# A change to a kernel

A Trainium2 kernel in raw Bass. Each change is traced through the code before it is run; then its result is given, and at the end why.

## The inputs

From the reference program:

~~~python
D_MODEL = 1024
BATCH = 1
SEQ = 256
DEPTH = 1
PLE_DIM = 256
D_POOL = 512
POOL_WINDOWS = (2, 4, 8, 16)
N_POOL_GROUPS = len(POOL_WINDOWS)
POOL_GROUP = D_POOL // N_POOL_GROUPS
D_ATTN = D_MODEL - D_POOL
N_HEADS = 8
HEAD_DIM = D_ATTN // N_HEADS
MOBA_BLOCK = 256
MOBA_TOPK = 3
Q_CHUNK = 32
NUM_BUCKETS = 32
MAX_DISTANCE = 128
D_FF = 2816
CONV_WIDTH = 3
EPS = 1e-6
D_IN = D_POOL + 3 * D_ATTN
DEPTH_2 = 2
CONV_WIDTH_2 = 512
CONV_K = 3
SWA_HEADS = 8
SWA_KV_HEADS = 2
SWA_HEAD_DIM = 64
WINDOW = 128
SWA_BLOCK = 128
GLA_HEADS = 4
GLA_DK = 64
GLA_DV = 128
GLA_GATE_RANK = 16
GLA_GATE_TAU = 16.0
GLA_CHUNK = 64
MLA_HEADS = 4
MLA_Q_RANK = 256
MLA_KV_RANK = 128
MLA_NOPE = 64
MLA_ROPE = 32
MLA_V = 128
MLA_BLOCK = 128
ROPE_THETA = 10000.0
D_FF_2 = ((-(-8 * D_MODEL // 3) + 255) // 256) * 256
ALPHA = (2.0 * DEPTH_2) ** 0.25
BETA = (8.0 * DEPTH_2) ** -0.25
LN_EPS = 1e-5
RMS_EPS = 1e-6
N_EVEN = (DEPTH_2 + 1) // 2
N_ODD = DEPTH_2 // 2
EVEN_IN = sum(EVEN_SPLITS)
def setup_inputs(seed=0):
    out = dict(first_inputs(seed))
    for name, value in second_inputs(seed + 1).items():
        if name != "x":
            out[name + "_2"] = value
    return out
def setup_inputs(seed=0):
    import zlib
    import numpy as np
    out = dict(_drawn_inputs(seed))
    spreads = {}
    factors = {'conv_b': 3.52,
     'ev_sinks_2': 8.0,
     'od_gla_w_gate_2': 3.902,
     'od_gla_b_gate_2': 8.0,
     'od_gla_norm_g_2': 8.0,
     'od_mla_q_norm_g_2': 8.0,
     'od_mla_kv_norm_g_2': 8.0}
    for name, (base, spread) in spreads.items():
        noise = np.random.default_rng([zlib.crc32(name.encode()), seed]).standard_normal(out[name].shape)
        drawn = base * np.exp(spread * noise) if base else spread * noise
        out[name] = __import__('jax').numpy.asarray(drawn.astype(out[name].dtype))
    for name, factor in factors.items():
        out[name] = (out[name] * factor).astype(out[name].dtype)
    return out
~~~

## The kernel

This version passes the check below. Parts that the changes do not touch are left out, as marked.

~~~python
from contextlib import ExitStack
import math
import numpy as np
import concourse.bass as bass
from concourse import mybir
F32 = mybir.dt.float32
F32R = mybir.dt.float32r
U8 = mybir.dt.uint8
ALU = mybir.AluOpType
ACT = mybir.ActivationFunctionType
AX_X = mybir.AxisListType.X
P = 128
SEQ = 256
D = 1024
NCH = D // P
# ... lines 16 to 23 left out
MLA_H, MLA_QK = 4, 96
NEG = -1e30
UNIT = 1024
SLOTS = 6
# ... lines 28 to 47 left out
LEVELS = (0, 1, 2, 4, 8, 16, 32, 64)
class Cursor:
    def __init__(self):
        self.n, self.turn, self.per = 0, None, 0
    def at(self, more=0):
# ... lines 53 to 59 left out
class Chain:
    def __init__(self, eng, sem):
        self.eng, self.sem, self.count = eng, sem, Cursor()
    def done(self, ins):
        self.count.n += 1
        return ins.then_inc(self.sem, 1)
    def settle(self):
        self.eng.wait_ge(self.sem, self.count.at())
def build(nc, d, out):
    with ExitStack() as ctx:
# ... lines 70 to 82 left out
        sq = sb("sq", [P, NCH, SEQ])
        proj = sb("proj", [P, 16, SEQ])
# ... lines 85 to 90 left out
        bias = sb("bias", [P, HEADS, 384])
        logit = sb("logit", [P, 2, 384])
        probT = sb("probT", [P, 2, 384])
        stat = sb("stat", [P, 2, 8])
        work = sb("work", [P, 17, SEQ])
        vec = sb("vec", [P, N_VEC])
        ident = sb("ident", [P, P])
        flip = sb("flip", [P, P])
        mean_w = sb("mean_w", [P, 3, P])
        wpool = sb("wpool", [P, 4, P])
        w_gate = sb("w_gate", [16, 256])
        rel = sb("rel", [BUCKETS + 1, HEADS])
        invc = sb("invc", [P, 4, 16])
        masks = sb("masks", [P, 2, 384])
        rope = sb("rope", [P, SEQ])
        gmask = sb("gmask", [P, len(LEVELS), P], U8)
        scan0 = sb("scan0", [P, SEQ])
        pt = sb("pt", [P, 2, SEQ])
        ps = ctx.enter_context(nc.psum_tensor("ps", [P, 8, 512], F32))
        scratch = nc.dram_tensor("bias_rows", (HEADS, 384), F32, kind="Internal")
        gmask_f = proj[:, 12:16, :].rearrange("p a b -> p (a b)").rearrange("p (l k) -> p l k", l=len(LEVELS))
        skew = y
        strip = work[0:BUCKETS + 1, 15:17, 0:192]
        table = work[0:HEADS, 13:15, 0:192]
        pads = work[:, 0:13, :].rearrange("p a b -> p (a b)")[:, 0:12 * (16 + SEQ)] \
            .rearrange("p (k c t) -> p k c t", k=3, c=4)
        u_pad, pad_b, pad_c = pads[:, 0], pads[:, 1], pads[:, 2]
        h_hi, h_lo = mix_hi[:, 0:2, :], mix_lo[:, 0:2, :]
        p_hi, p_lo = mix_hi[:, 2:4, :], mix_lo[:, 2:4, :]
        h_fp, gate, conv, gate_n = (proj[:, i:i + 2, :] for i in (0, 2, 4, 6))
        flat = work[:, :, :].rearrange("p a b -> p (a b)")
        att = flat[:, 0:1024].rearrange("p (a b) -> p a b", a=2)
# ... lines 123 to 129 stand in the diff
        mk = wide[:, 1024:2048].rearrange("p (h t) -> p h t", h=4)
        mv = wide[:, 2048:3072].rearrange("p (t n) -> p t n", t=2)
        swa_k = y[:, 0, :]
        gla_o = proj[:, 12:16, :].rearrange("p (a c) t -> p a (c t)", a=2)
        names = """vec_loaded consts_loaded late_loaded pool_const table_ready table_copied table_stored skew_loaded
            flip_done bias_copied split_hi_done split_done units_done sq_ready sq_summed mean_done stat_done var_ready tok_rinv_ready spread_done
            x_ready norm_hi operand_ready acc_free z_ready centred evac
            pooled pool_mixed mix_ready scores_done logits_done shift_ready probs_done probs_scaled
            probT_done probT_copied heads_done conv_done gate_act h_ready scaled
            p_hi_done p_split sig_done gate_z gate_zb softplus_done decay_ready decay_exp decayed
            level_done level_kept cross_kept gla_out gla_sq gla_copied
            mla_sq mla_normed rinv_ready mla_hi mla_split rope_done mla_evac
            act_step dve_step result_ready acc_done pool_step gate_summed rinv_copied out_stored""".split()
        S = {n: sem(n) for n in names}
        raw_loaded = [sem(f"raw_loaded_{s}") for s in range(SLOTS)]
        EV_IN, EV_EVEN, EV_ODD = 0, 14, 14 + 19
        x_loaded = [sem(f"x_loaded_{i}") for i in range(4)]
        POOL_CONSTS = 8
        level_bank = (0, 2, 6, 0, 2, 6, 6, 0)
        STATISTICS = (2, 2, 2, 2, 2, 2, 4, 8, 2, 2)
        def bank(b, a=0, n=512):
            return ps[:, b, a:a + n]
        def chunk(b, c):
            return ps[:, b, c * SEQ:c * SEQ + SEQ]
        def acc(c):
            return chunk(c // 2, c % 2)
        def pair(t, i):
            return t[:, 2 * i:2 * i + 2, :]
        def bank2(b):
            return ps[:, b, :].rearrange("p (c t) -> p c t", c=2)
        def vcol(name, c, n=1):
            at = VEC[name] + c
            return vec[:, at:at + n]
        def fp(ap):
            return ap.bitcast(F32)
        def over(ap, n):
            return ap.unsqueeze(1).to_broadcast([ap.shape[0], n, ap.shape[1]])
        def halves(t, m):
            v = t.rearrange("p (g r) -> p g r", r=2 * m)
            return v[:, :, 0:m], v[:, :, m:2 * m]
# ... lines 170 to 174 left out
        def _(sp):
# ... lines 176 to 183 left out
            with sp.Fori(1, rounds) as r:
                at = [sp.snap(r * SLOTS + s) for s in range(SLOTS)]
                for s in range(SLOTS):
                    sp.wait_ge(S["split_done"], r * SLOTS + (s - SLOTS + 1))
                    sp.dma_start(raw[:, s, :], d["stream"][bass.ds(at[s], 1)].rearrange("a p n -> p (a n)")
# ... lines 189 to 196 left out
        consts = [("rel", rel[:]), ("strip", strip), ("ident", ident[:]), ("flip", flip[:]), ("invc", invc[:])]
        late_consts = [("wpool", wpool[:]), ("masks", masks[:]), ("p", pt[:]), ("rope", rope[:]), ("gmask", gmask_f),
                       ("scan0", scan0[:]), ("w_gate", w_gate[:])]
        @block.gpsimd
        def _(pool):
            def inverse_root(i):
                n = STATISTICS[i]
                pool.wait_ge(S["var_ready"], i + 1)
                m = pool.tensor_tensor(tok_rinv[:, 0:n], tok_var[:, 0:n], minus_half[:, 0:n], ALU.pow)
                if i == 2:
                    m.then_inc(S["pool_step"], 1)
                    pool.wait_ge(S["pool_step"], 1)
                    m = pool.tensor_copy(tok_ffn[:], tok_rinv[:, 0:2])
                if i == 3:
                    m.then_inc(S["pool_step"], 1)
                    pool.wait_ge(S["pool_step"], 2)
                    m = pool.tensor_tensor(tok_rinv[:, 0:2], tok_rinv[:, 0:2], tok_ffn[:], ALU.mult)
                m.then_inc(S["tok_rinv_ready"], 1)
            pool.memset(mean_w[:, 0, :], 1.0 / D).then_inc(S["pool_const"], 1)
            pool.memset(mean_w[:, 1, :], 1.0 / 256).then_inc(S["pool_const"], 1)
            pool.memset(mean_w[:, 2, :], 1.0 / 128).then_inc(S["pool_const"], 1)
            pool.memset(minus_half[:], -0.5).then_inc(S["pool_const"], 1)
            pool.memset(pad_b[:, :, 0:16], 0.0).then_inc(S["pool_const"], 1)
            pool.memset(pad_c[:, :, 0:16], 0.0).then_inc(S["pool_const"], 1)
            pool.memset(u_pad[:, :, 0:16], 0.0).then_inc(S["pool_const"], 1)
            inverse_root(0)
            pool.wait_ge(S["table_copied"], 1)
            pool.dma_start(scratch.ap().rearrange("h (a b) -> h a b", a=2), table).then_inc(S["table_stored"], 16)
            pool.wait_ge(S["table_stored"], 16)
            pool.dma_start(skew[:], bass.AP(scratch, 0, [[1, P], [384, HEADS], [1, SEQ]])
                           ).then_inc(S["skew_loaded"], 16)
            pool.wait_ge(S["late_loaded"], 16 * len(late_consts))
# ... lines 229 to 234 stand in the diff
                if i > 2:
                    pool.wait_ge(S["decay_exp"], i - 2)
                m, g = LEVELS[min(i, 7)], gdd[:, i % 2, :]
                bl, br = halves(gb, m)
                dl, dr = halves(g, m)
                ref = bl[:, :, m - 1:m].to_broadcast(list(bl.shape))
                b, dd = quarters(gb), quarters(g)
                if i < 7:
                    pool.tensor_tensor(dl, ref, bl, ALU.subtract).then_inc(S["pool_step"], 1)
                    pool.tensor_tensor(dr, br, ref, ALU.subtract).then_inc(S["decay_ready"], 1)
                elif i == 7:
                    pool.tensor_tensor(dl, ref, bl, ALU.subtract).then_inc(S["pool_step"], 1)
                    pool.tensor_copy(dr, br).then_inc(S["decay_ready"], 1)
# ... lines 248 to 254 stand in the diff
                                       ).then_inc(S["pool_step"], 1)
                    pool.tensor_copy(dd[2], b[2]).then_inc(S["pool_step"], 1)
                    pool.tensor_tensor(dd[3], b[3], b[2][:, :, 63:64].to_broadcast(list(b[0].shape)), ALU.add
                                       ).then_inc(S["decay_ready"], 1)
                if i == inverse_root_at:
                    inverse_root(6)
            for i in range(7, len(STATISTICS)):
                inverse_root(i)
        @block.tensor
        def _(pe):
            unit, sq_count, hidden, head_count = Cursor(), Cursor(), Cursor(), Cursor()
            def take():
                pe.wait_ge(S["split_done"], unit.at(1))
                return unit.n % SLOTS
            def given(last):
                last.then_inc(S["units_done"], 1)
                unit.n += 1
            def three(o, wh, wl, xh, xl, start, stop, **kw):
                pe.matmul(o, wh, xh, start=start, stop=False, **kw)
                pe.matmul(o, wh, xl, start=False, stop=False, **kw)
                return pe.matmul(o, wl, xh, start=False, stop=stop, **kw)
            def first_chunks(o, p, operand):
                slots = (unit.n % SLOTS, (unit.n + 1) % SLOTS)
                for part in (((0,), (1,)) if operand == 0 else ((0, 1),)):
                    pe.wait_ge(S["split_done"], unit.at(part[-1] + 1))
                    for k in range(NCH):
                        if k % 2 == 0:
                            pe.wait_ge(S["norm_hi"], 4 * operand + k // 2 + 1)
                        w = slice(k * P, k * P + P)
                        for i in part:
                            s, dst = slots[i], (o, p)[i]
                            pe.matmul(dst, w_hi[:, s, w], op_hi[:, k, :], start=k == 0, stop=False)
                            pe.matmul(dst, w_lo[:, s, w], op_hi[:, k, :], start=False, stop=False)
                for k in range(NCH):
                    if k % 2 == 0:
                        pe.wait_ge(S["operand_ready"], 4 * operand + k // 2 + 1)
                    w = slice(k * P, k * P + P)
                    m = [pe.matmul(dst, w_hi[:, s, w], op_lo[:, k, :], start=False, stop=k == NCH - 1)
                         for dst, s in zip((o, p), slots)]
                for last in m:
                    given(last)
            def out_chunk(o):
                s = take()
                for k in range(NCH):
                    w = slice(k * P, k * P + P)
                    m = three(o, w_hi[:, s, w], w_lo[:, s, w], op_hi[:, k, :], op_lo[:, k, :], k == 0, k == NCH - 1)
                given(m)
            def in_chunk(xh, xl, first, last, by_bank=True, half=None):
                s = take()
                for c in range(NCH) if half is None else range(4 * half, 4 * half + 4):
                    w = slice(c * P, c * P + P)
# ... lines 306 to 311 left out
            def token_unit(n, xh, xl, k0, kn, last, s=None, col=0, banks=(4, 5)):
                s = take()
                for k in range(kn):
                    w = slice(k * n, k * n + n)
                    for t in range(2):
                        tok = slice(t * P, t * P + P)
                        o = bank(banks[t], 0, n)
# ... lines 319 to 323 left out
            def mean_over_features(b, src):
                for piece in range(1, 4):
                    z_seen[0] += 1
                    pe.wait_ge(S["z_ready"], z_seen[0])
                    for c in (2 * piece, 2 * piece + 1):
                        z = sq[:, c - 2, :] if piece == 1 else src[:, c, :]
# ... lines 330 to 340 left out
            def square_mean(b):
                def src(c):
# ... lines 343 to 345 left out
                    return sq[:, c, :]
                token_means(b, [(0, 0, [lambda c=c: src(c) for c in (0, 1, 4)])])
            sums = [0]
            def spread(places):
                spreads[0] += 1
                pe.wait_ge(S["tok_rinv_ready"], spreads[0])
                for i, (col, b, at) in enumerate(places):
                    m = pe.matmul(bank(b, at, P), tok_rinv[:, col:col + 1].to_broadcast([P, P]), ident[:],
# ... lines 354 to 392 left out
            def attention(n, q, k, v, o, fillers, mixed, between={}):
                h0 = head_count.n
                fillers = [[c if isinstance(c, tuple) else (c, None) for c in f] for f in fillers]
                order = [c for f in fillers for c, _ in f]
# ... lines 397 to 399 left out
                def scores(h):
# ... lines 401 to 403 left out
                    pe.matmul(bank(b, 0, P), q(h)[:, 0:P], k(h)[:, 0:P], start=True, stop=True)
                    pe.matmul(bank(b, P, SEQ), q(h)[:, P:SEQ], k(h), start=True, stop=True
                              ).then_inc(S["scores_done"], 1)
                def turn(h):
# ... lines 408 to 411 left out
                    for j in range(3):
                        m = pe.transpose(bank(6, j * P, P), logit[:, g % 2, j * P:j * P + P], ident[:])
# ... lines 414 to 439 left out
            def bias_tile(h):
# ... lines 441 to 444 left out
                pe.matmul(bank(h % 4, 0, P), flip[:], skew[:, h, P:SEQ], start=True, stop=True)
                pe.matmul(bank(h % 4, P, SEQ), flip[:], skew[:, h, :], start=True, stop=True
# ... lines 447 to 469 left out
            for g in range(4):
                m = pe.matmul(chunk(6 + g // 2, g % 2), wpool[:, g, :], proj[:, g, :], start=True, stop=True)
            m.then_inc(S["pool_mixed"], 1)
            pe.wait_ge(S["evac"], EV_IN + 14)
            attention(
                HEADS,
                q=lambda h: proj[h % 2 * 64:h % 2 * 64 + 64, 4 + h // 2, :],
                k=lambda h: proj[h % 2 * 64:h % 2 * 64 + 64, 8 + h // 2, :],
# ... lines 478 to 487 left out
            for c in range(NCH):
                if c >= 4:
                    pe.wait_ge(S["sig_done"], c - 3)
                if c == 0:
                    first_chunks(chunk(5, 0), chunk(6, 0), 2)
                elif c > 1:
                    out_chunk(chunk(4 + (c + 1) % 4, 0))
            for c in range(17):
                if c >= 4:
                    pe.wait_ge(S["evac"], EV_EVEN + c - 3)
                if c == 0:
                    first_chunks(chunk(0, 0), chunk(1, 0), 3)
                elif c > 1:
                    out_chunk(chunk(c % 4, 0))
            token_unit(128, op_hi, op_lo, 0, 8, True)
            pe.wait_ge(S["evac"], EV_EVEN + 19)
            attention(
                HEADS,
                q=lambda h: proj[h % 2 * 64:h % 2 * 64 + 64, 12 + h // 2, :],
                k=lambda h: swa_k[h % 2 * 64:h % 2 * 64 + 64, :],
                v=lambda h, t: vtok[:, t, h % 2 * 64:h % 2 * 64 + 64],
                o=lambda h: (h % 2 * 64, 12 + h // 2 if h % 2 == 0 else None),
                fillers=[[0], [1], [2], [(3, 0)], [(3, 1)], [(4, 0)], [(4, 1)], [(5, 0)], [(5, 1), (6, 0)], [(6, 1), 7]], mixed=lambda c: c + 9)
            mean_over_features(4, y)
            mean_square(7)
            feed_forward(4)
            mean_over_features(4, y)
            mean_square(7)
            def level(i):
                b = level_bank[i]
                if i:
                    pe.wait_ge(S["decayed"], i)
                before = [j for j in range(i) if level_bank[j] == b]
# ... lines 521 to 535 stand in the diff
                    pe.wait_ge(S["evac"], EV_ODD + c - 3)
                if c == 0:
                    first_chunks(chunk(0, 0), chunk(1, 0), 5)
                elif c > 1:
                    out_chunk(chunk(c % 4, 0))
                if c == 5:
                    pe.wait_ge(S["evac"], EV_ODD + 5)
                    for a in range(2):
                        m = pe.matmul(chunk(7, a), w_gate[:, a * P:a * P + P], proj[0:16, 2, :], start=True, stop=True)
                    m.then_inc(S["gate_z"], 1)
            pe.wait_ge(S["mla_sq"], 1)
            token_means(6, [(0, 1, [sq[:, 4, :], sq[:, 5, :]]), (2, 2, [sq[:, 6, :]])])
            pe.wait_ge(S["evac"], EV_ODD + 12)
            for i in range(4):
                token_unit(512, op_hi, op_lo, 2 * i, 2, i == 3)
                if i == 2:
                    pe.wait_ge(S["rinv_ready"], 1)
                    pe.wait_ge(S["gate_zb"], 1)
                level(i)
                if i == 0:
                    spread([(j, 6, j * P) for j in range(4)])
            level(4)
            level(5)
            s = take()
            pe.wait_ge(S["mla_split"], 1)
            pe.wait_ge(S["level_kept"], 4)
            for h in range(MLA_H):
                for k in range(2):
                    w = slice(k * 512 + h * P, k * 512 + h * P + P)
                    m = three(chunk(h // 2, h % 2), w_hi[:, s, w], w_lo[:, s, w], mix_hi[:, 4 + k, :],
                              mix_lo[:, 4 + k, :], k == 0, k == 1)
            given(m)
            level(6)
            s = take()
            pe.wait_ge(S["level_kept"], 5)
            pe.wait_ge(S["evac"], EV_ODD + 14)
            for h in range(MLA_H):
                w = slice(h * P, h * P + P)
                three(chunk(2 + h // 2, h % 2), w_hi[:, s, w], w_lo[:, s, w], mix_hi[:, 6, :], mix_lo[:, 6, :], True, True)
            for t in range(2):
                a, b = mix_hi[:, 6, t * P:t * P + P], mix_lo[:, 6, t * P:t * P + P]
                pe.matmul(bank(4 + t), a, w_hi[:, s, 512:1024], start=True, stop=False)
                pe.matmul(bank(4 + t), a, w_lo[:, s, 512:1024], start=False, stop=False)
                m = pe.matmul(bank(4 + t), b, w_hi[:, s, 512:1024], start=False, stop=True)
            given(m)
            pe.wait_ge(S["mla_evac"], 1)
            pe.wait_ge(S["rope_done"], 1)
            level(7)
            pe.wait_ge(S["mla_evac"], 3)
            def across():
# ... lines 586 to 595 stand in the diff
                for h in range(GLA_H):
                    a, r = h // 2, h % 2
                    v0, v1 = vtok[:, 0, h * P:h * P + P], vtok[:, 1, h * P:h * P + P]
                    pe.matmul(bank(2 + a, r * SEQ, P), v0, att[:, r, 2 * a * P:2 * a * P + P], start=True, stop=True)
                    pe.matmul(bank(2 + a, r * SEQ + P, P), v1, att[:, r, (2 * a + 1) * P:(2 * a + 2) * P],
                              start=True, stop=False)
                    m = pe.matmul(bank(2 + a, r * SEQ + P, P), v0, cross[:, r, a * P:a * P + P], start=False, stop=True)
                m.then_inc(S["gla_out"], 1)
            def gla_statistic():
                pe.wait_ge(S["gla_sq"], 2)
                token_means(4, [(2 * h, 2, [sq[:, h, :]]) for h in range(GLA_H)])
            attention(
                MLA_H,
                q=lambda h: mq[0:MLA_QK, h, :], k=lambda h: mk[0:MLA_QK, h, :],
                v=lambda h, t: mv[:, t, h * P:h * P + P],
                o=lambda h: (0, 16 + h if h else None),
                fillers=[[], [], [], [4], [5], [6, 7, 0, 1, 2, 3]],
                mixed=lambda c: 17 + c - 4 if c >= 4 else 22 if c < 2 else 24,
                between={0: across, 2: gla_values, 3: lambda: pe.wait_ge(S["gla_copied"], 1), 4: gla_statistic,
                         5: lambda: spread([(2 * h + t, 4 + h // 2, h % 2 * SEQ + t * P)
                                            for h in range(GLA_H) for t in range(2)])})
            mean_over_features(4, y)
            mean_square(7)
            feed_forward(6)
            mean_over_features(4, y)
            mean_square(7)
            assert unit.n == UNITS
        @block.scalar
        def _(act):
            own = Chain(act, S["act_step"])
            unit, split, head_count, hidden = (Cursor() for _ in range(4))
            def split_hi():
                s, turn = split.n % SLOTS, split.n // SLOTS
                act.wait_ge(raw_loaded[s], 16 * turn + 16 if split.turn is None else split.turn * 16 + (16 * turn + 16))
                if split.turn is not None or split.n >= SLOTS:
                    act.wait_ge(S["units_done"], split.at(1 - SLOTS))
# ... lines 632 to 637 left out
            def unit_done():
                act.wait_ge(S["units_done"], unit.at())
# ... lines 640 to 646 left out
            def squares(i, src):
                act.activation(pair(sq, i), src, ACT.Square).then_inc(S["sq_ready"], 1)
# ... lines 649 to 661 left out
            def operand_hi_plus(shift, layer):
                for i in range(4):
                    act.wait_ge(S["scaled"], seen["scaled"] + i + 1)
                    for c in (2 * i, 2 * i + 1):
                        m = act.activation(op_hi[:, c, :], sq[:, c, :], ACT.Identity, bias=vcol(shift, layer * 8 + c))
                    m.then_inc(S["norm_hi"], 1)
                seen["scaled"] += 4
            def copy_out(dst, src, func=ACT.Copy, scale=1.0):
                act.activation(dst, src, func, scale=scale).then_inc(S["evac"], 1)
# ... lines 671 to 679 left out
            def attention(n, fillers, sink=None, between={}):
                h0 = head_count.n
                for t in range(n + 2):
                    if t >= 2:
# ... lines 684 to 687 left out
                        act.activation(probT[:, g % 2, :], bank(6, 0, 384), ACT.Copy).then_inc(S["probT_copied"], 1)
                    for _ in range(fillers[t]):
# ... lines 690 to 745 left out
            for _ in range(3):
# ... lines 747 to 754 left out
            for i in range(4):
                step()
                for h in (2 * i, 2 * i + 1):
                    act.wait_ge(S["flip_done"], h + 1)
                    act.activation(bias[:, h, :], bank(h % 4, 0, 384), ACT.Copy).then_inc(S["bias_copied"], 1)
            unit_done()
            for t in range(2):
                copy_out(vtok[:, t, :], bank(4 + t), scale=tok_rinv[:, t:t + 1])
# ... lines 763 to 776 left out
            for c in range(NCH):
                step()
                unit_done()
                act.activation(sq[:, c, :], chunk(4 + (c + 1) % 4, 0), ACT.Sigmoid).then_inc(S["sig_done"], 1)
            operand_hi(x, "x_ready")
            for c in range(17):
                step()
                unit_done()
                copy_out(proj[:, c, :] if c < 16 else swa_k, chunk(c % 4, 0))
            step()
            unit_done()
            for t in range(2):
                copy_out(vtok[:, t, 0:P], bank(4 + t, 0, P))
# ... lines 790 to 795 left out
            def decay(i):
                act.wait_ge(S["decay_ready"], i)
                if i > 2:
                    act.wait_ge(S["decayed"], i - 2)
                act.activation(gee[:, i % 2, :], gdd[:, i % 2, :], ACT.Exp, scale=1.0 / GLA_TAU
                               ).then_inc(S["decay_exp"], 1)
            places = (8, 9, 10, 11, 2, 0, 1, 3, 4, 5, 6, 7)
            for c in range(12):
                step()
                unit_done()
                copy_out(proj[:, places[c], :], chunk(c % 4, 0), ACT.Silu if c < 4 else ACT.Copy,
                         0.125 if c in (8, 9) else 1.0)
                if c == 6:
                    act.wait_ge(S["gate_zb"], 1)
                    own.done(act.activation(ge, gd, ACT.Abs))
                    own.settle()
                    own.done(act.activation(ge, ge, ACT.Exp, scale=-1.0))
                    own.settle()
                    act.activation(ge, ge, ACT.Ln, bias=1.0).then_inc(S["softplus_done"], 1)
                if c == 8:
                    act.wait_ge(S["evac"], EV_ODD + 8)
                    own.done(act.activation(sq[:, 4:6, :], proj[:, 0:2, :], ACT.Square))
                    act.activation(sq[:, 6, :], proj[:, 3, :], ACT.Square).then_inc(S["mla_sq"], 1)
# ... lines 819 to 827 left out
            for t in range(2):
                copy_out(vtok[:, t, :], bank(4 + t))
# ... lines 830 to 842 left out
            for b in range(2):
                m = act.activation(mv[:, b, :], bank(4 + b), ACT.Copy)
            m.then_inc(S["mla_evac"], 1)
            def gla_leaves():
                act.wait_ge(S["gla_out"], 1)
                for a in range(2):
                    act.activation(pair(sq, a), bank2(2 + a), ACT.Square).then_inc(S["gla_sq"], 1)
                for a in range(2):
                    m = act.activation(gla_o[:, a, :], bank(2 + a), ACT.Copy)
# ... lines 852 to 859 left out
        def _(dve):
            own = Chain(dve, S["dve_step"])
            unit, split, stats, hidden, head_count, ln = (Cursor() for _ in range(6))
            hi_n, means, acc_n, scaled_n = [0], [0], [0], [0]
            def split_lo():
                s = split.n % SLOTS
                dve.wait_ge(S["split_hi_done"], split.at(1))
# ... lines 867 to 873 left out
            def unit_done():
                dve.wait_ge(S["units_done"], unit.at())
            def chained(ins):
                own.done(ins)
                own.settle()
# ... lines 879 to 885 left out
            def sum_squares(half):
# ... lines 887 to 889 left out
                m = dve.tensor_tensor(pair(sq, i), pair(sq, i), pair(sq, i + 1), ALU.add)
                if half:
                    chained(m)
                    m = dve.tensor_tensor(sq[:, 4, :], sq[:, 4, :], sq[:, 5, :], ALU.add)
                m.then_inc(S["sq_summed"], 1)
            sq_seen = [0]
            def hand_statistic(b, eps, deferred=False):
# ... lines 897 to 901 left out
                mean = bank(b, 0, n)
# ... lines 903 to 922 left out
            def post_norm(gain, operand=None, deferred=False):
# ... lines 924 to 929 left out
                own.done(leave(0))
                sum_squares(1)
                for b in (1, 2):
                    own.done(leave(b))
# ... lines 934 to 949 left out
            def layer_norm(gain, shift, layer, final=False):
                for b in range(4):
                    acc_complete(b)
                    m = dve.scalar_tensor_tensor(pair(y, b), pair(x, b), ALPHA, bank2(b), ALU.mult, ALU.add)
                    if b < 2:
                        own.done(m)
                    else:
                        m.then_inc(S["z_ready"], 1)
                    if b == 1:
                        own.settle()
                        dve.tensor_tensor(pair(sq, 0), pair(y, 0), pair(y, 1), ALU.add).then_inc(S["z_ready"], 1)
# ... lines 961 to 972 left out
                for c in range(NCH):
                    own.done(dve.tensor_scalar(y[:, c, :], y[:, c, :], vcol(gain, layer * 8 + c), None, ALU.mult))
                own.settle()
                dve.wait_ge(S["spread_done"], stats.n)
                r = over(chunk(7, 1), 2)
                def piece(i):
                    dve.tensor_tensor(pair(sq, i), pair(y, i), r, ALU.mult).then_inc(S["scaled"], 1)
                    scaled_n[0] += 1
                def rest(c):
                    return dve.scalar_tensor_tensor(op_lo[:, c, :], sq[:, c, :], vcol(shift, layer * 8 + c),
                                                    fp(op_hi[:, c, :]), ALU.add, ALU.subtract)
                def shifted(i):
                    for c in (2 * i, 2 * i + 1):
                        m = dve.tensor_scalar(x[:, c, :], sq[:, c, :], vcol(shift, layer * 8 + c), None, ALU.add)
# ... lines 987 to 992 left out
                else:
                    with_lo(piece, rest)
                    for i in range(4):
                        own.done(shifted(i))
                    own.settle()
# ... lines 998 to 1001 left out
            def logits(g, tile, scale, sink):
# ... lines 1003 to 1006 left out
                dve.scalar_tensor_tensor(logit[:, r, :], bank(4 + r, 0, 384), scale, tile, ALU.mult, ALU.add
                                         ).then_inc(S["logits_done"], 1)
                dve.wait_ge(S["logits_done"], g + 1)
                own.done(dve.reduce_max(stat[:, r, 0:1], logit[:, r, 0:P], AX_X))
# ... lines 1011 to 1016 left out
            def normalise(g, sink):
# ... lines 1018 to 1022 left out
                own.done(dve.tensor_scalar(logit[:, r, 0:P], logit[:, r, 0:P], stat[:, r, 4:5], None, ALU.mult))
                dve.tensor_scalar(logit[:, r, P:384], logit[:, r, P:384], stat[:, r, 5:6], None, ALU.mult
                                  ).then_inc(S["probs_scaled"], 1)
            def attention(n, tile, scale, fillers, per_chunk, sink=None, between={}):
                h0 = head_count.n
                for t in range(n + 2):
# ... lines 1029 to 1037 left out
                    for _ in range(fillers[t]):
# ... lines 1039 to 1047 left out
            def feed_forward(convolve, late=0):
                j0 = hidden.n
                skip = [late]
                def wcol(at, j):
                    return vec[:, bass.ds(j + (VEC["conv_w"] + at), 1)] if not isinstance(j, int) else \
                        vec[:, j + VEC["conv_w"] + at:j + VEC["conv_w"] + at + 1]
# ... lines 1054 to 1082 left out
                with dve.Fori(0, turns) as i:
                    unit.enter(i, 6)
                    split.enter(i, 6)
                    own.count.enter(i, per)
# ... lines 1087 to 1092 left out
                    own.count.leave(turns)
# ... lines 1094 to 1105 left out
            for _ in range(3):
                split_lo()
            for c in range(16):
# ... lines 1109 to 1118 left out
                if c < 12:
                    unit_done()
                    dve.tensor_tensor(u_pad[:, c, 16:] if c < 4 else proj[:, c, :], chunk(c % 4, 0), rinv[:, 0:SEQ],
# ... lines 1122 to 1130 left out
                if c == 7:
                    sums = [pad_b, pad_c, pad_b, pad_c]
                    for g in range(4):
                        own.done(dve.scalar_tensor_tensor(proj[:, g, :], sums[g][:, g, 16:], 0.5 ** (g + 1),
                                                          u_pad[:, g, 16:], ALU.mult, ALU.subtract))
                    own.settle()
                    for g in range(4):
                        own.done(dve.tensor_tensor(proj[:, g, 0:16], sums[g][:, g, 16:32], invc[:, g, :], ALU.mult))
                    own.settle()
                    dve.tensor_tensor(proj[:, 0:4, 0:16], proj[:, 0:4, 0:16], u_pad[:, :, 16:32], ALU.subtract
# ... lines 1141 to 1154 left out
            for c in range(NCH):
                step()
                dve.wait_ge(S["sig_done"], c + 1)
                chained(dve.tensor_tensor(sq[:, c, :], sq[:, c, :], acc(c), ALU.mult))
                m = dve.tensor_tensor(x[:, c, :], x[:, c, :], sq[:, c, :], ALU.add)
                if c % 2:
                    m.then_inc(S["x_ready"], 1)
            for i in range(4):
                lo_piece(i, x)
            for c in range(18):
                step()
                if c == 13:
                    dve.wait_ge(S["evac"], EV_EVEN + 12)
                    z = proj[:, 4:8, :]
                    chained(dve.tensor_tensor(z, z, proj[:, 8:12, :], ALU.mult))
                if c == 14:
                    for tap in (2, 1, 0):
                        for g in range(4):
                            w = vcol("ev_conv_w", 4 * tap + g)
                            if tap == 2:
                                m = dve.tensor_scalar(sq[:, g, :], z[:, g, :], w, None, ALU.mult)
                            else:
                                a = 2 - tap
                                m = dve.scalar_tensor_tensor(sq[:, g, a:], z[:, g, 0:SEQ - a], w, sq[:, g, a:],
                                                             ALU.mult, ALU.add)
                            own.done(m)
                        own.settle()
                if c == 15:
                    chained(dve.tensor_tensor(sq[:, 0:4, :], sq[:, 0:4, :], proj[:, 0:4, :], ALU.mult))
                if c == 16:
                    put_mix(0, 4, sq[:, 0:4, :])
            attention(HEADS, lambda h: masks[:, 1, :], DH ** -0.5, [1, 1, 1, 0, 1, 0, 1, 0, 1, 2], 2,
                      sink=lambda h: h // 2 + 4 * (h % 2))
            layer_norm("ln_mix_g", "ln_mix_b", 0)
            feed_forward(False)
# ... lines 1190 to 1211 stand in the diff
            lo_q, hi_q = slice(64, 96), slice(96, 128)
# ... lines 1213 to 1218 stand in the diff
                    dve.wait_ge(S["gate_z"], 1)
                    own.done(dve.tensor_scalar(gd[:, 0:SEQ], chunk(7, 0), vcol("b_gate", 0), None, ALU.add))
                    dve.tensor_scalar(gd[:, SEQ:512], chunk(7, 1), vcol("b_gate", 1), None, ALU.add
                                      ).then_inc(S["gate_zb"], 1)
                if c == 7:
                    own.done(dve.tensor_tensor(turned_k[:, 0, :], proj[lo_q, 2, :], cos, ALU.mult))
                    chained(dve.tensor_tensor(turned_k[:, 1, :], proj[hi_q, 2, :], sin, ALU.mult))
# ... lines 1226 to 1231 stand in the diff
                    dve.tensor_tensor_scan(gb[:, SEQ:512], scan0[:], gd[:, SEQ:512], 0.0, ALU.mult, ALU.add
                                           ).then_inc(S["gate_summed"], 1)
            hand_statistic(6, RMS_EPS)
            dve.wait_ge(S["evac"], EV_ODD + 12)
            for i in range(1, 7):
                if i < 5:
                    step()
                decayed(i, LEVELS[i])
                if i > 1:
                    keep(i - 2)
                if i == 2:
                    dve.wait_ge(S["spread_done"], stats.n)
                    dve.tensor_copy(rinv[:], bank(6)).then_inc(S["rinv_ready"], 1)
                    dve.wait_ge(S["rinv_ready"], 1)
                    for j in range(2):
                        own.done(dve.scalar_tensor_tensor(y[:, j, :], proj[:, j, :], vcol("q_g", j), rinv[:, 0:SEQ],
                                                          ALU.mult, ALU.mult))
                    dve.scalar_tensor_tensor(y[:, 2, :], proj[:, 3, :], vcol("kv_g", 0), rinv[:, SEQ:512],
                                             ALU.mult, ALU.mult).then_inc(S["mla_normed"], 1)
                if i == 4:
                    dve.wait_ge(S["mla_hi"], 1)
                    dve.tensor_tensor(mix_lo[:, 4:7, :], y[:, 0:3, :], fp(mix_hi[:, 4:7, :]), ALU.subtract
                                      ).then_inc(S["mla_split"], 1)
            step()
            decayed(7, LEVELS[7])
            keep(5)
            turned = sq[lo_q, 4:8, :]
            unit_done()
            for b in range(2):
                own.done(dve.tensor_tensor(mq[lo_q, 2 * b:2 * b + 2, :],
                                           ps[lo_q, b, :].rearrange("p (c t) -> p c t", c=2), over(cos, 2), ALU.mult))
                own.done(dve.tensor_tensor(turned[:, 2 * b:2 * b + 2, :],
                                           ps[hi_q, b, :].rearrange("p (c t) -> p c t", c=2), over(sin, 2), ALU.mult))
            own.settle()
            dve.tensor_tensor(mq[lo_q, :, :], mq[lo_q, :, :], turned, ALU.add).then_inc(S["rope_done"], 1)
            step()
            keep(6)
            decayed(8, 128)
# ... lines 1270 to 1277 stand in the diff
                for a in range(2):
                    o, gr = gla_o[:, a, :], proj[:, 8 + 2 * a:10 + 2 * a, :].rearrange("p c t -> p (c t)")
                    chained(dve.scalar_tensor_tensor(o, o, vcol("gla_g", 0), bank(4 + a), ALU.mult, ALU.mult))
                    chained(dve.tensor_tensor(o, o, gr, ALU.mult))
                    put_mix(2 * a, 2, o.rearrange("p (c t) -> p c t", c=2))
            attention(MLA_H, lambda h: masks[:, 0, :], MLA_QK ** -0.5, [0, 0, 0, 1, 1, 6], 1,
                      between={0: keep_across, 4: lambda: hand_statistic(4, RMS_EPS), 5: gla_norm_and_gate})
            layer_norm("ln_mix_g", "ln_mix_b", 1)
            feed_forward(False, late=2)
            layer_norm("ln_ffn_g", "ln_ffn_b", 1, final=True)
            assert unit.n == UNITS and split.n == UNITS, (unit.n, split.n)
def units_of(w, per_chunk):
    k, n = w.shape
    t = w.reshape(k // P, P, n // P, P)
    if per_chunk == "out":
        return t.transpose(2, 1, 0, 3).reshape(n // P, P, k)
    return t.transpose(0, 1, 2, 3).reshape(k // P, P, n)
def token_units(w):
    k, n = w.shape
    per = UNIT // n
    return w.reshape(k // P // per, per, P, n).transpose(0, 2, 1, 3).reshape(-1, P, UNIT)
def feed_forward_units(w_gate, w_up, w_down):
    g, u, dn = units_of(w_gate, "out"), units_of(w_up, "out"), units_of(w_down, "in")
    order = [g[0], u[0], g[1], u[1]]
    for j in range(2, NFF):
        order += [dn[j - 2], g[j], u[j]]
    return np.stack(order + [dn[NFF - 2], dn[NFF - 1]])
def stream_of(i):
    zero = lambda k, n: np.zeros((k, n), np.float32)
    w = i["w_in"][0]
    parts = [units_of(w[:, 0:1536], "out"), token_units(w[:, 1536:]), units_of(i["w_out"][0], "in"),
             feed_forward_units(i["w_up"][0][:, :D_FF], i["w_up"][0][:, D_FF:], i["w_down"][0]),
             units_of(i["w_ple"][0], "in"), units_of(i["w_ple_gate"][0], "out")]
# ... lines 1311 to 1317 left out
    gq, gk, gv, low, gr, cq, ckv, kr = np.split(w, np.cumsum([256, 256, 512, 16, 512, 256, 128])[:7], axis=1)
    turned = lambda t: np.concatenate([t[:, 16:], t[:, :16]], 1)
    misc = np.concatenate([low, zero(D, 48), kr, turned(kr)], 1)
    parts += [units_of(np.concatenate([gr, misc, cq, ckv, gq, gk], 1), "out"), token_units(gv)]
# ... lines 1322 to 1324 left out
    kk = [np.concatenate([ukv[:, h * 192:h * 192 + 64], zero(P, 64)], 1) for h in range(MLA_H)]
    vv = [ukv[:, h * 192 + 64:h * 192 + 192] for h in range(MLA_H)]
    parts += [np.concatenate([q[:P], q[P:]], 1)[None], np.concatenate(kk + vv, 1)[None],
# ... lines 1328 to 1341 left out
def constants():
# ... lines 1343 to 1357 left out
    gmask = [(s == t)] + [(s // (2 * m) == t // (2 * m)) & (s % (2 * m) < m) & (t % (2 * m) >= m) for m in LEVELS[1:]]
# ... lines 1359 to 1364 left out
    return {"strip": strip.reshape(BUCKETS + 1, 2, 192), "flip": np.eye(P)[::-1], "ident": np.eye(P),
            "invc": np.tile(invc[None], (P, 1, 1)), "masks": np.stack([causal, window], 1), "rope": rope,
            "gmask": np.stack(gmask, 1),
# ... lines 1368 to 1392 left out
~~~

## The check

Each version is built for the chip and then run in the instruction-level simulator with its race detector on. The run must end, and the outputs must be finite and agree with the reference within bounds. A version can fail by a data race, a semaphore race, a deadlock, NaN or inf, wrong values, a read of memory that it has not written, or a refusal by the build. The simulator fills memory that was never written with NaN and refuses most reads of bytes that still belong to an earlier tile. The race detector takes semaphore waits and drains, with what follows from them, as order. Queue order serves between TensorE's matmuls and transposes, except in the row-tile case below; on another engine it does not order a compute instruction's write after an earlier compute instruction's read, whatever the distance. It also counts as data races, when nothing orders them, two engines on one PSUM bank and 32-partition quadrant, reads included; two matmuls from different row tiles of one tiling mode into one bank and quadrant; and two Pool instructions in which different Q7 cores both read or both write the same 16 partitions, the cores being counted from each operand's start partition. A wait on an engine's compute instruction covers its earlier compute instructions. Most reads of SBUF or PSUM bytes last written under another tensor's name are refused, padding included.

## Change 1, to the kernel above

~~~diff
--- before.py
+++ after.py
@@ -123,7 +123,8 @@
         gb, gd, ge = flat[:, 1024:1536], flat[:, 1536:2048], flat[:, 2048:2560]
         gdd = proj[:, 12:16, :].rearrange("p (a c) t -> p a (c t)", a=2)
         gee = flat[:, 1536:2560].rearrange("p (a b) -> p a b", a=2)
-        gqk = flat[:, 2560:3584].rearrange("p (a b) -> p a b", a=2)
+        gk = flat[:, 2560:3584].rearrange("p (i b) -> p i b", i=2)
+        gq = [v.rearrange("p b (h k) -> p b h k", h=2) for v in (sq[:, 0:4, :], y[:, 4:8, :])]
         cross = flat[:, 3584:4096].rearrange("p (a b) -> p a b", a=2)
         wide = bias[:, :, :].rearrange("p a b -> p (a b)")
         mq = wide[:, 0:1024].rearrange("p (h t) -> p h t", h=4)
@@ -229,6 +230,7 @@
             pool.tensor_copy(gmask[:], gmask_f).then_inc(S["pool_const"], 1)
             for i in range(1, 6):
                 inverse_root(i)
+            pool.memset(gk, 0.0).then_inc(S["pool_step"], 1)
             pool.wait_ge(S["gate_summed"], 1)
             inverse_root_at = 2
             for i in range(1, 9):
@@ -248,7 +250,7 @@
                 else:
                     pool.tensor_tensor(dd[0], b[0][:, :, 63:64].to_broadcast(list(b[0].shape)), b[0], ALU.subtract
                                        ).then_inc(S["pool_step"], 1)
-                    pool.wait_ge(S["pool_step"], 2 + 8)
+                    pool.wait_ge(S["pool_step"], 3 + 8)
                     pool.tensor_tensor(dd[0], dd[0], b[1][:, :, 63:64].to_broadcast(list(b[0].shape)), ALU.add
                                        ).then_inc(S["pool_step"], 1)
                     pool.tensor_tensor(dd[1], b[1][:, :, 63:64].to_broadcast(list(b[0].shape)), b[1], ALU.subtract
@@ -521,15 +523,16 @@
                 if before:
                     pe.wait_ge(S["level_kept"], before[-1] + 1)
                 for a in range(2):
-                    for h in range(2):
-                        r = slice(h * 64, h * 64 + 64)
-                        for t in range(2):
-                            if i:
-                                at = a * SEQ + t * P
-                                kk = qq = gqk[r, i % 2, at:at + P]
-                            else:
-                                kk, qq = proj[r, 6 + a, t * P:t * P + P], proj[r, 4 + a, t * P:t * P + P]
-                            mm = pe.matmul(bank(b + h, (2 * a + t) * P, P), kk, qq, start=True, stop=True)
+                    for t in range(2):
+                        at = a * SEQ + t * P
+                        if i:
+                            mm = pe.matmul(bank(b + a, t * SEQ, SEQ), gk[:, i % 2, at:at + P],
+                                           gq[i % 2][:, 2 * a + t, :, :], start=True, stop=True)
+                            continue
+                        for h in range(2):
+                            r = slice(h * 64, h * 64 + 64)
+                            mm = pe.matmul(bank(b + a, t * SEQ + h * P, P), proj[r, 6 + a, t * P:t * P + P],
+                                           proj[r, 4 + a, t * P:t * P + P], start=True, stop=True)
                 mm.then_inc(S["level_done"], 1)
             for c in range(12):
                 if c >= 4:
@@ -586,10 +589,8 @@
                 pe.wait_ge(S["decayed"], 8)
                 pe.wait_ge(S["level_kept"], 7)
                 for a in range(2):
-                    for h in range(2):
-                        r = slice(h * 64, h * 64 + 64)
-                        m = pe.matmul(bank(6 + h, a * P, P), gqk[r, 0, a * SEQ:a * SEQ + P],
-                                      gqk[r, 0, a * SEQ + P:a * SEQ + SEQ], start=True, stop=True)
+                    m = pe.matmul(bank(6, a * SEQ, SEQ), gk[:, 0, a * SEQ:a * SEQ + P], gq[0][:, 2 * a + 1, :, :],
+                                  start=True, stop=True)
                 m.then_inc(S["level_done"], 1)
             def gla_values():
                 pe.wait_ge(S["cross_kept"], 1)
@@ -1190,22 +1191,38 @@
             layer_norm("ln_ffn_g", "ln_ffn_b", 0)
             def decayed(i, m):
                 dve.wait_ge(S["decay_exp"], i)
+                if i == 1:
+                    own.settle()
+                    dve.wait_ge(S["pool_step"], 3)
                 if i > 2:
                     dve.wait_ge(S["level_done"], i - 1)
-                dst = gqk[:, i % 2 if m <= 64 else 0, :]
-                (ol, orr), (el, er) = halves(dst, m), halves(gee[:, i % 2, :], m)
+                e = gee[:, i % 2, :]
+                (ol, _), (el, _) = halves(gk[:, i % 2, :], m), halves(e, m)
                 kl, _ = halves(proj[:, 6:8, :].rearrange("p a t -> p (a t)"), m)
-                _, qr = halves(proj[:, 4:6, :].rearrange("p a t -> p (a t)"), m)
                 own.done(dve.tensor_tensor(ol, el, kl, ALU.mult))
-                dve.tensor_tensor(orr, er, qr, ALU.mult).then_inc(S["decayed"], 1)
+                queries = proj[:, 4:6, :].rearrange("p a t -> p (a t)")
+                for h in range(2):
+                    r = slice(h * 64, h * 64 + 64)
+                    if m <= 64:
+                        dst = gq[i % 2][r, :, h, :].rearrange("p b (g k) -> p b g k", k=2 * m)[:, :, :, m:2 * m]
+                        er, qr = (v[r, :].rearrange("p (b g k) -> p b g k", b=4, k=2 * m)[:, :, :, m:2 * m]
+                                  for v in (e, queries))
+                    else:
+                        dst = gq[i % 2][r, :, h, :].rearrange("p (a t) k -> p a t k", t=2)[:, :, 1, :]
+                        er, qr = (v[r, :].rearrange("p (a t k) -> p a t k", a=2, t=2)[:, :, 1, :] for v in (e, queries))
+                    m_ = dve.tensor_tensor(dst, er, qr, ALU.mult)
+                    if h == 0:
+                        own.done(m_)
+                m_.then_inc(S["decayed"], 1)
             def keep(i):
                 dve.wait_ge(S["level_done"], i + 1)
                 if i:
                     dve.wait_ge(S["level_kept"], i)
-                mask = gmask[:, i, :].unsqueeze(1).to_broadcast([P, 4, P])
+                mask = gmask[:, i, :].unsqueeze(1).unsqueeze(1).to_broadcast([P, 2, 2, P])
+                into = att[:, :, :].rearrange("p h (a t k) -> p a t h k", a=2, t=2)
                 for r in range(2):
-                    m = dve.copy_predicated(att[:, r, :].rearrange("p (a k) -> p a k", a=4), mask,
-                                            bank(level_bank[i] + r).rearrange("p (a k) -> p a k", a=4))
+                    m = dve.copy_predicated(into[:, r], mask,
+                                            bank(level_bank[i] + r).rearrange("p (t h k) -> p t h k", t=2, h=2))
                     if r == 0:
                         own.done(m)
                 m.then_inc(S["level_kept"], 1)
@@ -1213,6 +1230,7 @@
             cos, sin = rope[lo_q, :], rope[hi_q, :]
             turned_k = y[lo_q, 4:7, :]
             own.done(dve.memset(att, 0.0))
+            own.done(dve.memset(gq[0], 0.0))
             for c in range(12):
                 step()
                 if c == 6:
@@ -1226,6 +1244,7 @@
                     chained(dve.tensor_tensor(turned_k[:, 2, :], turned_k[:, 0, :], turned_k[:, 1, :], ALU.add))
                     own.done(dve.tensor_copy(mk[lo_q, :, :], over(turned_k[:, 2, :], 4)))
                 if c == 8:
+                    own.done(dve.memset(gq[1], 0.0))
                     dve.wait_ge(S["softplus_done"], 1)
                     chained(dve.scalar_tensor_tensor(gd, gd, 0.0, ge, ALU.min, ALU.subtract))
                     own.done(dve.tensor_tensor_scan(gb[:, 0:SEQ], scan0[:], gd[:, 0:SEQ], 0.0, ALU.mult, ALU.add))
@@ -1270,8 +1289,8 @@
             keep(7)
             def keep_across():
                 dve.wait_ge(S["level_done"], 9)
-                own.done(dve.tensor_copy(cross[:, 0, :], bank(6, 0, SEQ)))
-                dve.tensor_copy(cross[:, 1, :], bank(7, 0, SEQ)).then_inc(S["cross_kept"], 1)
+                dve.tensor_copy(cross[:, :, :].rearrange("p h (a k) -> p a h k", a=2),
+                                bank(6).rearrange("p (a h k) -> p a h k", a=2, h=2)).then_inc(S["cross_kept"], 1)
             def gla_norm_and_gate():
                 dve.wait_ge(S["spread_done"], stats.n)
                 dve.wait_ge(S["gla_copied"], 1)
~~~

### Trace

1. The hunks, in order.
- `gqk` becomes `gk` (same bytes, `flat[:, 2560:3584]`); `gq[0]` aliases `sq[:, 0:4, :]`, `gq[1]` aliases `y[:, 4:8, :]`, each viewed as [P, 4, 2, 128].
- Pool gains `memset(gk, 0.0)` with `pool_step` +1.
- The Pool wait at i = 8 goes from `2 + 8` to `3 + 8`.
- `level(i)`: for i > 0, one 128-row matmul per (a, t) into `bank(b + a, t * SEQ, SEQ)`; for i = 0, an inner loop over `h` into `bank(b + a, t * SEQ + h * P, P)`.
- `across`: two matmuls into bank 6 only.
- `decayed`: new waits at i = 1; keys to `gk`, queries to `gq` per 64-partition half.
- `keep`: 4-D mask and destination `into[:, r]`.
- Two VectorE memsets, of `gq[0]` and `gq[1]`.
- `keep_across`: one copy out of bank 6.

2. `pool_step` count. `inverse_root(2)` and `inverse_root(3)` give 1 and 2, the memset gives 3. Trips i = 1..6 add one each (9), i = 7 gives 10, and the first subtract of i = 8 gives 11. The wait `3 + 8` = 11 matches. VectorE's `wait_ge(S["pool_step"], 3)` is first met by the memset, since all increments come from Pool in that order.

3. Does the memset of `gk` collide with earlier users of those bytes? Flat 2560..3584 is `work` rows 10 to 13. These overlap `pad_c` (flat 2176..3264) and `table` (row 13). The memset follows `inverse_root(5)`, which waits `var_ready` ≥ 6, raised by VectorE far after the pooling phase. `table` was read by a DMA that Pool awaited with `table_stored` ≥ 16. The `pad_c` memset by Pool has its consumer's wait in lines left out. Rows 10 to 13 have no printed user in the feed-forward.

4. Level 0 on TensorE, by hand. `level_bank[0]` = 0, so b = 0, and `if i:` is false.
- a = 0, t = 0, h = 0: operands `proj[0:64, 6, 0:128]` and `proj[0:64, 4, 0:128]`; output `bank(0, 0, 128)`.
- a = 0, t = 0, h = 1: operands `proj[64:128, 6, 0:128]` and `proj[64:128, 4, 0:128]`; output `bank(0, 128, 128)`.
- a = 0, t = 1: h = 0 to bank 0 columns 256..383, h = 1 to columns 384..511.
- a = 1: the same four into bank 1.
Each output spans all 128 PSUM partitions, since the stationary operand has 128 columns, so every quadrant of the bank is written.

5. Are these two row tiles in one bank and quadrant? The Trainium skill, "TensorE: Matmul & The Clock Gate", states that the row position of a tile follows the partition at which the operands start in SBUF. So h = 0 runs on rows 0..63 and h = 1 on rows 64..127, both with 64 rows and 128 columns: one tiling mode, different row tiles. The removed code wrote `bank(b + h, ...)`, which gave each row tile its own bank (h = 0 to bank 0, h = 1 to bank 1). The new index `b + a` does not depend on `h`. Between the two matmuls stands no wait; the only increment is `mm.then_inc(S["level_done"], 1)` after the loops. The Trainium skill, "PSUM — Partial Sum Buffer", states that different row tiles may not access one bank at the same time, that software must synchronise them, and that disjoint columns give no protection against a bank collision. The check grants queue order between TensorE instructions except across row tiles and names this pair as a data race. The first two matmuls of `level(0)` form that pair, on every schedule.

6. Is anything met earlier? The memset of `gq[0]` writes `sq[:, 0:4, :]` straight after `layer_norm("ln_ffn_g", "ln_ffn_b", 0)`. VectorE's own reads of `sq` there end in `own.done(shifted(i))` and `own.settle()`, which covers its earlier `rest` reads. ScalarE's reads in `operand_hi_plus` raise `norm_hi`; `rest` reads `op_hi`, and its wait sits in `with_lo`, which is left out. TensorE's reads of `sq` for the statistics precede `spread_done`, awaited by `dve.wait_ge(S["spread_done"], stats.n)`. ScalarE's writes at c = 8 go to `sq[:, 4:7]`, outside `gq[0]`.

7. The memset of `gq[1]` at c = 8 writes `y[:, 4:8]`, which contains `turned_k = y[64:96, 4:7]`. At c = 7 the last instruction on those bytes is `own.done(dve.tensor_copy(mk[lo_q, :, :], over(turned_k[:, 2, :], 4)))`, a read with no `settle` after it. The next printed VectorE datapath lines are `step()` for c = 8 and the memset. The body of `step` and most of `split_lo` are left out; if no wait there covers the copy, this write after read is a second data race, met before `level(0)`. The printed lines show no such wait.

8. Levels 1 to 7. `decayed(1)` settles the chain, which covers both `gq` memsets. For i = 1, m = 1, `dst` is [64, 4, 64, 1] and `er`, `qr` have the same shape, starting at the same partition. `gq` is block-diagonal: head h's queries sit on partitions 64h..64h+63 in column half h, zeros elsewhere, so the 128-row contraction yields per-head scores. Output is 256 columns, inside one bank. Slot reuse at i = 3 waits `level_done` ≥ 2, that is levels 0 and 1 done, which frees slot 1; at i = 8 it waits 7, levels 0..6, which frees slot 0. Stale entries from earlier levels are finite and fall outside `gmask`, which keeps left-half keys and right-half queries.

9. `keep`. Bank `b + r` now holds a = r with columns (t, h, k); `into[:, r]` is (t, h, k) with steps 128, 512, 1 in `att`. The layouts agree with what `gla_values` reads, `att[:, r, (2a+t)·P...]`. The operands now have three free dimensions; whether `copy_predicated` accepts that, the Trainium skill does not say.

10. `across`. `decayed(8, 128)` writes keys to `gk[:, 0]` columns 0..127 and 256..383, and all 128 columns of blocks 1 and 3 of `gq[0]`. The matmuls read these and fill bank 6 as (a, h, k), which the copy maps to `cross` as h, (a k). `level_kept` ≥ 7 frees bank 6 after `keep(6)`. ScalarE's later squares into `sq[:, 0:4]` wait `gla_out`, issued after `across`.

11. Weighing. The counts, shapes and layouts hold, and no printed line breaks a build rule. The unsettled read of `turned_k` under the `gq[1]` memset is possible and would come first; the two row tiles writing bank 0 in `level(0)` are certain on every schedule. Both are data races, so the version is expected to build and then stop at the race detector.

Verdict before the run: it fails with a data race (chance of passing: 4 in 100).

### Result

The version failed with a data race.

~~~text
RaceCondition: Single-core race (core 0)
WRITE(y) without proper synchronization with prior op READ(y) which is DVE instruction #793, but this WRITE is only synchronized with DVE instructions through #792.
Prior Instruction I-6443 : DVE TensorCopy wait:S[dve_step]>=330 out=[dt.float32@bias_set+197632:[[3072, 32], [1, 1024]]] in=[dt.float32@y_set+132608:[[2048, 32], [0, 4], [1, 256]]]  update:S[dve_step]++1
Current Instruction I-6446 : DVE Memset out=[dt.float32@y_set+1024:[[2048, 128], [1, 1024]]] mode=Const constant=0  update:S[dve_step]++1
~~~

## Trying a fix

Step 7 already found this fault. Prior READ(y), DVE #793 (I-6443), is the TensorCopy of `turned_k[:, 2, :]` into `mk`; I-6446 is the unsettled `memset(gq[1], 0.0)`, synchronized only through #792. Placing it after `chained` on `gd` supplies the wait. Step 5's row tiles need separate banks too.

~~~diff
--- before.py
+++ after.py
@@ -532,5 +532,5 @@
                         for h in range(2):
                             r = slice(h * 64, h * 64 + 64)
-                            mm = pe.matmul(bank(b + a, t * SEQ + h * P, P), proj[r, 6 + a, t * P:t * P + P],
+                            mm = pe.matmul(bank(b + h, at, P), proj[r, 6 + a, t * P:t * P + P],
                                            proj[r, 4 + a, t * P:t * P + P], start=True, stop=True)
                 mm.then_inc(S["level_done"], 1)
@@ -1222,6 +1222,11 @@
                 into = att[:, :, :].rearrange("p h (a t k) -> p a t h k", a=2, t=2)
                 for r in range(2):
-                    m = dve.copy_predicated(into[:, r], mask,
-                                            bank(level_bank[i] + r).rearrange("p (t h k) -> p t h k", t=2, h=2))
+                    if i:
+                        m = dve.copy_predicated(into[:, r], mask,
+                                                bank(level_bank[i] + r).rearrange("p (t h k) -> p t h k", t=2, h=2))
+                    else:
+                        m = dve.copy_predicated(att[:, r, :].rearrange("p (a k) -> p a k", a=4),
+                                                gmask[:, i, :].unsqueeze(1).to_broadcast([P, 4, P]),
+                                                bank(level_bank[i] + r).rearrange("p (a k) -> p a k", a=4))
                     if r == 0:
                         own.done(m)
@@ -1245,7 +1250,7 @@
                     own.done(dve.tensor_copy(mk[lo_q, :, :], over(turned_k[:, 2, :], 4)))
                 if c == 8:
-                    own.done(dve.memset(gq[1], 0.0))
                     dve.wait_ge(S["softplus_done"], 1)
                     chained(dve.scalar_tensor_tensor(gd, gd, 0.0, ge, ALU.min, ALU.subtract))
+                    own.done(dve.memset(gq[1], 0.0))
                     own.done(dve.tensor_tensor_scan(gb[:, 0:SEQ], scan0[:], gd[:, 0:SEQ], 0.0, ALU.mult, ALU.add))
                     dve.tensor_tensor_scan(gb[:, SEQ:512], scan0[:], gd[:, SEQ:512], 0.0, ALU.mult, ALU.add
~~~

The wait inside `chained` counts the `mk` copy, so the moved memset follows that read, and `decayed(1)` still settles it. Level 0 again gives head h bank `b + h`, and `keep(0)` reads that layout into the same places of `att`. Counts stay as they are. The remaining risk is a left-out user of `sq`, `y` or `work` rows 10 to 13, or a value fault in the later levels; a pass is more likely. Chance of passing: 83 in 100.

The patched version passed the check.

The run confirms that with the memset behind `chained` the check finds no race; the patched version was not run on a chip. The patch cures the fault. It gives up the chance to run the memset of `gq[1]` before `softplus_done`, and the layout by `a` at level 0 alone. The bank change and its matching read in `keep(0)` were not tested alone, so the row-tile race rests on the rule.

## Why change 1 failed

The rule comes from the check and the message: on VectorE, queue order does not place a write after an earlier read. In the original kernel no memset followed the copy, and the `chained(...)` at c = 8 settled it before any later printed write to `y`.

Likely only the checker objects, and here message and skill differ. The Trainium skill, "VectorE: DVE Perf Modes", gives an undocumented model in which an instruction whose output starts in another quadrant than the last output waits for earlier VectorE work. The copy writes from partition 64, the memset from 0, so by that model the memset, or an instruction that `step()` issues between them, is held until the copy has finished. On a chip this was not run.

The trace in hindsight. Step 7 named the reported pair and placed it before `level(0)`. It rested on the left-out bodies of `step` and `split_lo`; the message settles that they hold no covering wait. Step 11 leaned on step 5's row-tile race as the certain fault; the run stopped at the other race, so step 5's pair was not run. Step 9's doubt is settled: the build accepted `copy_predicated` with three free dimensions, and the patched version, which keeps that form for levels above 0, passed. Steps 3 and 6 rested on left-out waits; the memsets of `gk` and `gq[0]` stand unchanged in the patched version, so the check finds them ordered.

To carry over. When a change adds a write over bytes that already have a user, such as a memset through a new alias on VectorE, find the earlier instructions that read those bytes under any name. On an engine other than TensorE, the reads of the same engine count too. Check that the write comes after a semaphore wait that covers those reads, or, where they are reads by the same engine's compute instructions, after a drain of that engine. A wait on a read itself serves, such as `own.settle()` after `own.done(...)`, and where a compute instruction reads, so does a wait on a later compute instruction of the reading engine.
